# A change to a kernel

A Trainium2 kernel in Tile. Each change is traced through the code before it is run; then its result is given, and at the end why.

## The inputs

From the reference program:

~~~python
D_MODEL = 1024
BATCH = 1
SEQ = 256
DEPTH = 2
MIX_WIDTH = D_MODEL
CONV_WIDTH = MIX_WIDTH // 2
CONV_GROUPS = 4
CONV_WIN = 31
DN_WIDTH = MIX_WIDTH - CONV_WIDTH
DN_HEADS = 4
DN_HEAD_DIM = DN_WIDTH // DN_HEADS
SHORT_CONV = 4
CHUNK = 64
D_FF_DENSE = 2816
N_EXPERTS = 8
TOP_K = 2
D_FF_EXPERT = 3584
N_DENSE = (DEPTH + 1) // 2
N_MOE = DEPTH // 2
DEEPNORM_ALPHA = (2 * DEPTH) ** 0.25
DEEPNORM_BETA = (8 * DEPTH) ** -0.25
LN_EPS = 1e-5
RMS_EPS = 1e-6
L2_EPS = 1e-6
IN_SIZES = (CONV_WIDTH, CONV_WIDTH, DN_WIDTH, DN_WIDTH, DN_WIDTH, DN_WIDTH, DN_HEADS, DN_HEADS)
IN_COLS = sum(IN_SIZES)
IN_SPLITS = tuple(int(s) for s in np.cumsum(IN_SIZES)[:-1])
kernel_name = "hybrid_conformer_deltanet_deepnorm_moe"
_drawn_inputs = setup_inputs
def setup_inputs(seed: int = 0) -> dict:
    key = jax.random.key(seed)
    ks = jax.random.split(key, 24)
    f32 = jnp.float32
    nrm = lambda k, shape, scale: jax.random.normal(k, shape, f32) * scale
    dt = jnp.exp(jax.random.uniform(ks[8], (DEPTH, DN_HEADS), f32, np.log(1e-3), np.log(1e-1)))
    return {
        "x": nrm(ks[0], (BATCH, SEQ, D_MODEL), 1.0),
        "w_in": nrm(ks[1], (DEPTH, D_MODEL, IN_COLS), D_MODEL ** -0.5),
        "conv_dw_w": nrm(ks[2], (DEPTH, CONV_WIN, CONV_WIDTH), CONV_WIN ** -0.5),
        "conv_dw_b": nrm(ks[3], (DEPTH, CONV_WIDTH), 0.02),
        "conv_ln_g": 1.0 + nrm(ks[4], (DEPTH, CONV_WIDTH), 0.02),
        "conv_ln_b": nrm(ks[5], (DEPTH, CONV_WIDTH), 0.02),
        "short_conv_w": nrm(ks[6], (DEPTH, SHORT_CONV, 3 * DN_WIDTH), SHORT_CONV ** -0.5),
        "a_log": jnp.log(jax.random.uniform(ks[7], (DEPTH, DN_HEADS), f32, 1.0, 16.0)),
        "dt_bias": dt + jnp.log(-jnp.expm1(-dt)),
        "out_norm_g": 1.0 + nrm(ks[9], (DEPTH, DN_HEAD_DIM), 0.02),
        "w_out": nrm(ks[10], (DEPTH, MIX_WIDTH, D_MODEL), MIX_WIDTH ** -0.5 * DEEPNORM_BETA),
        "ln_mix_g": 1.0 + nrm(ks[11], (DEPTH, D_MODEL), 0.02),
        "ln_mix_b": nrm(ks[12], (DEPTH, D_MODEL), 0.02),
        "ffn_w_gate": nrm(ks[13], (N_DENSE, D_MODEL, D_FF_DENSE), D_MODEL ** -0.5),
        "ffn_w_up": nrm(ks[14], (N_DENSE, D_MODEL, D_FF_DENSE), D_MODEL ** -0.5),
        "ffn_w_down": nrm(ks[15], (N_DENSE, D_FF_DENSE, D_MODEL), D_FF_DENSE ** -0.5 * DEEPNORM_BETA),
        "router_w": nrm(ks[16], (N_MOE, D_MODEL, N_EXPERTS), D_MODEL ** -0.5),
        "moe_w_gate": nrm(ks[17], (N_MOE, N_EXPERTS, D_MODEL, D_FF_EXPERT), D_MODEL ** -0.5),
        "moe_w_up": nrm(ks[18], (N_MOE, N_EXPERTS, D_MODEL, D_FF_EXPERT), D_MODEL ** -0.5),
        "moe_w_down": nrm(ks[19], (N_MOE, N_EXPERTS, D_FF_EXPERT, D_MODEL), D_FF_EXPERT ** -0.5 * DEEPNORM_BETA),
        "ln_ffn_g": 1.0 + nrm(ks[20], (DEPTH, D_MODEL), 0.02),
        "ln_ffn_b": nrm(ks[21], (DEPTH, D_MODEL), 0.02),
    }
def setup_inputs(seed=0):
    import zlib
    import numpy as np
    out = dict(_drawn_inputs(seed))
    spreads = {}
    factors = {'conv_dw_b': 4.045, 'conv_ln_g': 5.105, 'conv_ln_b': 5.693, 'out_norm_g': 8.0}
    for name, (base, spread) in spreads.items():
        noise = np.random.default_rng([zlib.crc32(name.encode()), seed]).standard_normal(out[name].shape)
        drawn = base * np.exp(spread * noise) if base else spread * noise
        out[name] = __import__('jax').numpy.asarray(drawn.astype(out[name].dtype))
    for name, factor in factors.items():
        out[name] = (out[name] * factor).astype(out[name].dtype)
    return out
~~~

## The kernel

This version passes the check below. Parts that the changes do not touch are left out, as marked.

~~~python
from contextlib import ExitStack
import concourse.bass as bass
import concourse.tile as tile
from concourse import mybir
from concourse._compat import with_exitstack
F32 = mybir.dt.float32
F32R = mybir.dt.float32r
BF16 = mybir.dt.bfloat16
I32 = mybir.dt.int32
U32 = mybir.dt.uint32
AF = mybir.ActivationFunctionType
OP = mybir.AluOpType
PSUM = bass.MemoryType.PSUM
P = 128
T = 256
D = 1024
KD = 8
NH = 4
CT = 4
CW = 31
NE = 8
FF = 2816
FE = 3584
ALPHA = 4.0 ** 0.25
LEVELS = (16, 32, 64)
NPOOL = ((12, 11), (12, 11))
ORDER = (('k', 'log', 'v', 'kk', 'q', 'c0', 'inv', 'c1'), ('k', 'log', 'v', 'kk', 'inv', 'q', 'c0', 'c1'))
GROUPS = {"c0": (0, 1), "c1": (2, 3), "k": (4, 5), "q": (6, 7), "v": (8, 9)}
LO = ('NNNMMMNNMDMMNNDD', 'NMNNNNNNDDMNNNDD')
DN_FIRST = True
RAW_BUFS = 7
RAW2 = 7
HL_BUFS = 4
C_ID, C_TRIU, C_STRIU, C_IOTA, C_NEGA, C_NEGL, C_MASK = 0, 128, 256, 384, 512, 640, 768
C_B16 = C_MASK + 128 * len(LEVELS)
C_M16, C_EYE4, C_N = C_B16 + 128, C_B16 + 256, C_B16 + 384
S_DWW, S_DWB, S_LNG, S_LNB, S_SCW, S_ALOG, S_DTB = 0, 124, 128, 132, 136, 184, 188
S_N = 192
@with_exitstack
def tile_hybrid_trunk(ctx: ExitStack, tc: tile.TileContext, A: dict, out: bass.AP, stop=None):
    nc = tc.nc
    pe, act, dve, pool = nc.tensor, nc.scalar, nc.vector, nc.gpsimd
    const = ctx.enter_context(tc.tile_pool(name="const", bufs=1))
    mixers = ExitStack()
    ctx.callback(mixers.close)
    mconst = mixers.enter_context(tc.tile_pool(name="mconst", bufs=1, side="right"))
    stream = ctx.enter_context(tc.tile_pool(name="stream", bufs=2))
    acts = ctx.enter_context(tc.tile_pool(name="acts", bufs=1))
    tiny = ctx.enter_context(tc.tile_pool(name="tiny", bufs=2))
    banks = ctx.enter_context(tc.tile_pool(name="banks", bufs=1, space=PSUM))
    class Psum:
        def __init__(self, **use):
            self.use = use
        def tile(self, shape, dt, name):
            tag = self.use[name]
            return banks.tile(shape, dt, name=name, tag=tag, bufs=4 if tag == "a" else 2)
    ones = const.tile([P, P], F32, name="ones")
    dve.memset(ones, 1.0)
    hold = {}
    xT = stream.tile([P, KD, T], F32, name="xT", tag="raw", bufs=RAW_BUFS)
    for i in range(2):
        nc.sync.dma_start(xT[:, 4 * i:4 * i + 4], A["xt"][:, 4 * i:4 * i + 4])
    cst = stream.tile([P, C_N], F32, name="cst", tag="raw", bufs=RAW_BUFS)
    small = mconst.tile([P, 2, S_N], F32, name="small")
    wlog = stream.tile([P, 3, KD, NE], F32, name="wlog", tag="raw", bufs=RAW_BUFS)
    xs = acts.tile([P, 2, D], F32, name="xs")
    ong = mconst.tile([P, 2, P], F32, name="ong")
    ahead = []
    def fetch(g):
        raw = stream.tile([P, 2048], F32, name="raw", bufs=RAW_BUFS)
        nc.sync.dma_start(raw, A["win"][0, g])
        ahead.append(raw)
# ... lines 73 to 82 left out
    keep = const.tile([P, 4, P], F32, name="keep")
    dve.tensor_copy(keep, cst[:, 0:4 * P].rearrange("p (a c) -> p a c", a=4))
    ident, triu, striu, iota = [keep[:, i] for i in range(4)]
    maskb = mconst.tile([P, len(LEVELS) + 3, P], BF16, name="maskb")
# ... lines 87 to 89 left out
    ident_a = const.tile([P, P], F32, name="ident_a")
    dve.tensor_scalar(ident_a, ident, ALPHA, None, op0=OP.mult)
    identb = mconst.tile([P, P], BF16, name="identb")
    dve.tensor_copy(identb, ident)
    negm = mconst.tile([P, 2, NH, P], BF16, name="negm")
    for i, c in enumerate((C_NEGA, C_NEGL)):
        dve.tensor_copy(negm[:, i], cst[:, c:c + P][:, None, :].to_broadcast([P, NH, P]))
    xTh = acts.tile([P, KD, T], F32R, name="xTh")
    xTl = acts.tile([P, KD, T], F32R, name="xTl")
# ... lines 99 to 103 left out
    def split_small(name, src, shape):
        h = mconst.tile(shape, F32R, name=name + "h")
        l = mconst.tile(shape, F32R, name=name + "l")
        dve.tensor_copy(h, src)
        dve.tensor_tensor(l, src, h.bitcast(F32), op=OP.subtract)
        return h, l
    wlh, wll = split_small("wlog", wlog[:, 0:2], [P, 2, KD, NE])
    rwt = const.tile([P, KD, NE], F32, name="rwt")
# ... lines 112 to 115 left out
    nega = mconst.tile([P, 2, NH], F32, name="nega")
    act.activation(nega, small[:, :, S_ALOG:S_ALOG + NH], AF.Exp)
    dve.tensor_scalar(nega, nega, -2.0, None, op0=OP.mult)
    def load_w(ap):
        n = hold.get("count", 0)
        hold["count"] = n + 1
        if n < len(ahead):
            return ahead[n]
        if "extra" in hold and n % (RAW_BUFS + RAW2) >= RAW_BUFS:
            raw = hold["extra"].tile([P, 2048], F32, name="raw2", bufs=RAW2)
        else:
            raw = stream.tile([P, 2048], F32, name="raw", bufs=RAW_BUFS)
        nc.sync.dma_start(raw, ap)
        return raw
    def split_half(raw, i, eng):
        eng = pool if eng == "P" else dve
        hi = stream.tile([P, 1024], F32R, name="whi", bufs=HL_BUFS)
        low = stream.tile([P, 1024], F32R, name="wlo", bufs=HL_BUFS)
        src = raw[:, i * 1024:(i + 1) * 1024]
        act.activation(hi, src, AF.Copy)
        eng.tensor_tensor(low, src, hi.bitcast(F32), op=OP.subtract)
        return hi, low
    def halves(ap, eng):
        raw = load_w(ap)
        for i in range(2):
            if eng == "N" or (eng == "M" and i):
                yield i, raw[:, i * 1024:(i + 1) * 1024], None
            else:
                yield i, *split_half(raw, i, eng)
    def stats(parts):
        st = tiny.tile([P, 2, 6], F32, name="ln_st")
        for n, p in enumerate(parts):
            dve.bn_stats(st[:, n], p)
        mv = tiny.tile([P, 2], F32, name="ln_mv")
        dve.bn_aggr(mv, st[:, 0:len(parts)])
        v = tiny.tile([P, 1], F32, name="ln_v")
        w = tiny.tile([P, 1], F32, name="ln_w")
        y = tiny.tile([P, 1], F32, name="ln_y")
        t = tiny.tile([P, 1], F32, name="ln_t")
# ... lines 155 to 158 left out
        for _ in range(3):
# ... lines 160 to 162 left out
    def rsqrt(v, n, tag):
        y = tiny.tile([P, n], F32, name="rs_y" + tag)
        t = tiny.tile([P, n], F32, name="rs_t" + tag)
        dve.tensor_scalar(t.bitcast(I32), v.bitcast(I32), 1, None, op0=OP.logical_shift_right)
        dve.tensor_scalar(y.bitcast(I32), t.bitcast(I32), -1.0, float(0x5F3759DF), op0=OP.mult, op1=OP.add)
        for _ in range(3):
            dve.tensor_tensor(t, y, y, op=OP.mult)
            dve.scalar_tensor_tensor(t, t, -0.5, v, op0=OP.mult, op1=OP.mult)
            dve.scalar_tensor_tensor(y, t, 1.5, y, op0=OP.add, op1=OP.mult)
        return y
    def prod3(ps, ah, al, bh, bl, start, stop):
        pe.matmul(ps, ah, bh, start=start, stop=False, skip_group_check=True)
        pe.matmul(ps, ah, bl, start=False, stop=False, skip_group_check=True)
        pe.matmul(ps, al, bh, start=False, stop=stop, skip_group_check=True)
    def prodw(ps, xh, xl, xf, wh, wl, start, stop, weights_still=False):
        if wl is None:
            a, b = (wh, xf) if weights_still else (xf, wh)
            pe.matmul(ps, a, b, start=start, stop=stop, skip_group_check=True)
        elif weights_still:
            prod3(ps, wh, wl, xh, xl, start, stop)
        else:
            prod3(ps, xh, xl, wh, wl, start, stop)
    def load_gb(g, b, l, own=None):
        if own is None:
            t = stream.tile([P, 2, D], F32, name="lngb", tag="raw", bufs=RAW_BUFS)
        else:
            t = own.tile([P, 2, D], F32, name="lngb", tag="raw2", bufs=RAW2)
        for i, s in enumerate((g, b)):
            nc.sync.dma_start(t[:, i], bass.AP(tensor=s.tensor, offset=s.offset + l * D, ap=[[0, P], [1, D]]))
        return t
    def residual(tb, rs):
        for n in range(2):
            pe.matmul(rs[n], ident_a, xs[:, tb, n * 512:(n + 1) * 512], start=True, stop=False, skip_group_check=True)
    def ln_apply(tb, rs, gb):
        mean, rstd = stats(rs)
        hs = [slice(hf * 512, (hf + 1) * 512) for hf in range(2)]
        for hf in range(2):
            dve.scalar_tensor_tensor(xs[:, tb, hs[hf]], rs[hf], mean, gb[:, 0, hs[hf]], op0=OP.subtract, op1=OP.mult)
        for hf in range(2):
            dve.scalar_tensor_tensor(xs[:, tb, hs[hf]], xs[:, tb, hs[hf]], rstd, gb[:, 1, hs[hf]], op0=OP.mult, op1=OP.add)
    def ln_out(acc, gb):
        st = tiny.tile([P, 2, 2, 6], F32, name="lo_st")
        mv = tiny.tile([P, 2, 2], F32, name="lo_mv")
        v = tiny.tile([P, 2], F32, name="lo_v")
        hs = [slice(hf * 512, (hf + 1) * 512) for hf in range(2)]
        for hf in range(2):
            for tb in range(2):
                dve.bn_stats(st[:, tb, hf], acc[:, tb, hs[hf]])
        for tb in range(2):
            dve.bn_aggr(mv[:, tb], st[:, tb])
        dve.tensor_scalar(v, mv[:, :, 1], 1e-5, None, op0=OP.add)
        rstd = rsqrt(v, 2, "o")
        for tb in range(2):
            for h in hs:
                dve.scalar_tensor_tensor(acc[:, tb, h], acc[:, tb, h], mv[:, tb, 0:1], gb[:, 0, h], op0=OP.subtract, op1=OP.mult)
        for tb in range(2):
            for h in hs:
                dve.scalar_tensor_tensor(acc[:, tb, h], acc[:, tb, h], rstd[:, tb:tb + 1], gb[:, 1, h], op0=OP.mult, op1=OP.add)
                nc.sync.dma_start(out[tb][:, h], acc[:, tb, h])
    def ln_turn(tb, psum, split=True, whole=None):
        for hf in range(2):
            pt = psum.tile([P, 4, P], F32, name="tr")
            for k in range(4):
                pe.transpose(pt[:, k], xs[:, tb, (hf * 4 + k) * P:(hf * 4 + k + 1) * P], ident)
            dst = (slice(None), slice(hf * 4, hf * 4 + 4), slice(tb * P, tb * P + P))
            if not split:
                if hf:
                    dve.tensor_copy(hold["xTf"][dst], pt)
                else:
                    act.activation(hold["xTf"][dst], pt, AF.Copy)
                continue
            act.activation(xTh[dst], pt, AF.Copy)
            if whole is not None:
                act.activation(whole[dst], pt, AF.Copy)
            dve.tensor_tensor(xTl[dst], pt, xTh[dst].bitcast(F32), op=OP.subtract)
    def rowlogits(pl_, psum, wh, wl, name):
        pl = psum.tile([NE, T], F32, name="sm")
        for k in range(KD):
            prod3(pl, wh[:, k], wl[:, k], xTh[:, k], xTl[:, k], k == 0, k == KD - 1)
        ls = pl_.tile([NE, T], F32, name=name + "_ls")
        dve.tensor_copy(ls, pl)
        pt = psum.tile([P, 2, NE], F32, name="sm")
        for tb in range(2):
            pe.transpose(pt[:, tb], ls[:, tb * P:(tb + 1) * P], ident[:NE, :NE])
        lg = pl_.tile([P, 2, NE], F32, name=name + "_lg")
        dve.tensor_copy(lg, pt)
        return lg
    def mixer(l):
        with ExitStack() as late:
            mb = late.enter_context(tc.tile_pool(name="mixb", bufs=1, side="right"))
            early = ExitStack()
            ma = early.enter_context(tc.tile_pool(name="mixa", bufs=1))
            class mx:
                @staticmethod
                def tile(shape, dt, name, tag=None, bufs=1):
                    tag = tag or name
                    return (mb if tag in ("Lm", "kT", "vT", "cv", "cp") else ma).tile(shape, dt, name=name, tag=tag, bufs=bufs)
            psum = Psum(sm="a", tr="a", mm="b", ca="c")
            sm_ = small[:, l]
            NI = 2 * NH
            def bc(m, n=NI):
                return m[:, None, :].to_broadcast([P, n, P])
            def inproj(g):
                pp = psum.tile([P, 2, T], F32, name="mm")
                for hf, hi, lo in halves(A["win"][l, g], LO[l][g]):
                    for m in range(2):
                        for kk in range(4):
                            k, c = 4 * hf + kk, slice(kk * 256 + m * P, kk * 256 + (m + 1) * P)
                            prodw(pp[:, m], xTh[:, k], xTl[:, k], hold["xF"][:, k], hi[:, c], lo if lo is None else lo[:, c],
                                  k == 0 and m == 0, k == KD - 1, True)
                return pp
            hp = mx.tile([P, CT, T + CW - 1], F32, name="hp")
            dve.memset(hp[:, :, 0:CW - 1], 0.0)
            def glu(half, g):
                pg = inproj(g)
                sg = mx.tile([P, 2, T], F32, name="sg", tag="scacc", bufs=3)
                act.activation(sg, pg, AF.Tanh, scale=0.5)
                pv = inproj(g + 1)
                dve.scalar_tensor_tensor(hp[:, 2 * half:2 * half + 2, CW - 1:], sg, 1.0, pv, op0=OP.add, op1=OP.mult)
            def shortconv(g, base, dst):
                for half in range(2):
                    acc = mx.tile([P, 2, T], F32, name="scacc", bufs=3)
# ... lines 285 to 292 left out
                    th = mx.tile([P, 2, T], F32, name="th", tag="scacc", bufs=3)
                    act.activation(th, acc, AF.Tanh)
                    dve.scalar_tensor_tensor(dst[:, 2 * half:2 * half + 2], th, 1.0, acc, op0=OP.add, op1=OP.mult)
            def logit_chain():
                lg = rowlogits(mx, psum, wlh[:, l], wll[:, l], "lg")
                eb = mx.tile([P, 2, NH], F32, name="eb")
                ab = mx.tile([P, 2, NH], F32, name="ab")
                ax = mx.tile([P, 2, NH], F32, name="ax")
                ea = mx.tile([P, 2, NH], F32, name="ea")
# ... lines 302 to 305 left out
                beta = mx.tile([P, 2, NH], F32, name="beta")
                dve.tensor_scalar(beta, eb, 1.0, None, op0=OP.add)
                dve.reciprocal(beta, beta)
                z, z2, sp = [mx.tile([P, 2, NH], F32, name=n) for n in ("z", "z2", "sp")]
# ... lines 310 to 319 left out
                gg = mx.tile([P, 2, NH], F32, name="gg")
                dve.tensor_tensor(gg, sp, nega[:, l][:, None, :].to_broadcast([P, 2, NH]), op=OP.mult)
                pgc = psum.tile([P, 2, 2, NH], F32, name="sm")
                pe.matmul(pgc[:, 0], triu, gg, start=True, stop=True)
                pe.matmul(pgc[:, 1], ones, gg, start=True, stop=True)
                gc = mx.tile([P, 2, 2, NH], F32, name="gc")
                dve.tensor_copy(gc, pgc)
                ng = mx.tile([P, 2, NH], F32, name="ng")
                dve.tensor_scalar(ng, pgc[:, 0], -1.0, None, op0=OP.mult)
                return beta, gc[:, 0], ng, gc[:, 1]
            kT = mx.tile([P, NH, T], F32, name="kT")
            qT = mx.tile([P, NH, T], F32, name="qT")
            vT = mx.tile([P, NH, T], F32, name="vT")
            L = mx.tile([P, 2, NH, P], F32, name="L")
            ssk = mx.tile([P, 2, NH], F32, name="ssk")
            r2, rb, sc = [mx.tile([P, 2, NH], F32, name=n) for n in ("r2", "rb", "sc")]
            Dm = mx.tile([P, NI, P], F32, name="Dm")
            Em = mx.tile([P, NI, P], F32, name="Em")
            Lf = L.rearrange("p a h c -> p (a h) c")
            def decay(dst, tb, which, col, bias):
                pd = psum.tile([P, NH, P], F32, name="sm")
                pe.matmul(pd, identb, negm[:, which], start=True, stop=False)
                for h in range(NH):
                    pe.matmul(pd[:, h], col[:, tb, h:h + 1].to_broadcast([P, P]), ident, start=False, stop=(h == NH - 1))
                for h in range(NH):
                    act.activation(dst[:, h], pd[:, h], AF.Exp, bias=bias[:, tb, h:h + 1])
            st = {}
            def logits():
                st["log"] = logit_chain()
            def keys():
                beta, gcum, ng, _ = st["log"]
                junk = mx.tile([P, NH, P], F32, name="junk", tag="dec", bufs=2)
                pks = []
                for tb in range(2):
                    ts = slice(tb * P, (tb + 1) * P)
                    decay(L[:, tb], tb, 1, ng, gcum)
                    pk = psum.tile([P, NH, P], F32, name="sm")
# ... lines 357 to 365 left out
            def inverse():
                Lx = mx.tile([P, NI, P], F32, name="X")
                dve.tensor_tensor(Lx, Lf, bc(m16), op=OP.mult)
                Lp = mx.tile([P, 16, NI], F32, name="Lp")
                dve.tensor_reduce(Lp.rearrange("p j i -> p i j"), Lx.rearrange("p i (b j) -> p i j b", j=16),
                                  axis=mybir.AxisListType.X, op=OP.add)
                Ld = mx.tile([P, 16, NI, 4], F32, name="Ld", tag="dec", bufs=2)
                dve.tensor_copy(Ld, Lp[:, :, :, None].to_broadcast([P, 16, NI, 4]))
                W = mx.tile([P, 16, 2, 16], F32, name="W", tag="dec", bufs=2)
                dve.transpose(W.rearrange("p j b r -> p (j b r)"), Ld.rearrange("p j i x -> p (j i x)"))
                Tt = mx.tile([P, 4, 2, 16], F32, name="Tt")
                dve.tensor_copy(Tt, eye4.rearrange("p (n b r) -> p n b r", n=4, b=2))
                tm = mx.tile([P, 4, 2, 16], F32, name="tm")
# ... lines 379 to 383 left out
                Dt = mx.tile([P, 4, 32], F32, name="Dt")
                dve.transpose(Dt.rearrange("p n x -> p (n x)"), Tt.rearrange("p n b r -> p (n b r)"))
                Dp = mx.tile([P, NI, 16], F32, name="Dp")
# ... lines 387 to 389 left out
                for tb in range(2):
                    pt = psum.tile([P, NH, P], F32, name="sm")
# ... lines 392 to 394 left out
                for lev in range(3):
                    last = lev == 2
                    Lm = mx.tile([P, NI, P], F32, name="Lm", bufs=2)
                    pool.tensor_tensor(Lm, Lf, bc(mask[lev]), op=OP.mult)
                    X = mx.tile([P, NI, P], F32, name="X")
                    for tb in range(2):
                        hs = range(tb * NH, (tb + 1) * NH)
                        hsl = slice(tb * NH, (tb + 1) * NH)
                        px = psum.tile([P, NH, P], F32, name="sm")
# ... lines 404 to 406 left out
                        pe_ = psum.tile([P, NH, P], F32, name="sm")
# ... lines 408 to 410 left out
                        if not last:
                            pd = psum.tile([P, NH, P], F32, name="sm")
# ... lines 413 to 422 left out
            attnT = mx.tile([P, 2, NH, P], F32, name="attnT", tag="L")
            for tb in range(2):
                ts = slice(tb * P, (tb + 1) * P)
                decay(attnT[:, tb], tb, 0, gcum, ng)
                pk = psum.tile([P, NH, P], F32, name="sm")
# ... lines 428 to 430 left out
            peg = psum.tile([P, NH, P], F32, name="sm")
            for h in range(NH):
                pe.transpose(peg[:, h], gcum[:, 1, h:h + 1].to_broadcast([P, P]), ident)
            qg = mx.tile([P, NH, P], F32, name="qg")
            act.activation(qg, peg, AF.Exp)
            pool.tensor_tensor(qg, qT[:, :, P:], qg, op=OP.mult)
            bK = mx.tile([P, NH], F32, name="bK")
            dve.tensor_tensor(bK, ng[:, 0], glast[:, 0], op=OP.add)
            sK = mx.tile([P, NH], F32, name="sK")
            act.activation(sK, bK, AF.Exp)
            sB = mx.tile([P, NH], F32, name="sB")
            act.activation(sB, gcum[:, 1], AF.Exp)
            dve.scalar_tensor_tensor(sB, sc[:, 1], -1.0, sB, op0=OP.mult, op1=OP.mult)
            ssq = mx.tile([P, 2, NH], F32, name="ssq")
            junk2 = mx.tile([P, NH, P], F32, name="junk2", tag="dec", bufs=2)
            for tb in range(2):
                pt = psum.tile([P, NH, P], F32, name="sm")
# ... lines 448 to 451 left out
            vb = mx.tile([P, 2, NH, P], F32, name="vb")
            kd = mx.tile([P, NH, P], F32, name="kd")
            for tb in range(2):
                pt = psum.tile([P, NH, P], F32, name="sm")
# ... lines 456 to 458 left out
            pt = psum.tile([P, NH, P], F32, name="sm")
# ... lines 460 to 462 left out
            yTh, yTl = [mx.tile([P, CT, T], F32R, name=n, tag=t) for n, t in (("yTh", "kT"), ("yTl", "vT"))]
            yF = mx.tile([P, CT, T], F32, name="yF", tag="Lm", bufs=2)
            zg = mx.tile([P, 2, NH, P], F32, name="zg", tag="qT")
            def gate_out(tb, po):
                oss = mx.tile([P, NH], F32, name="oss", bufs=2)
                oq = mx.tile([P, NH, P], F32, name="oq", tag="dec", bufs=2)
# ... lines 469 to 472 left out
                o = mx.tile([P, NH, P], F32, name="o", tag="dec", bufs=2)
                pt = psum.tile([P, NH, P], F32, name="sm")
# ... lines 475 to 479 left out
            u = mx.tile([P, 2, NH, P], F32, name="u", tag="Dm")
            SX = mx.tile([P, 2, NH, P], F32, name="SX", tag="X")
            S1, X2 = SX[:, 0], SX[:, 1]
            pu = psum.tile([P, NH, P], F32, name="sm")
# ... lines 484 to 486 left out
            pS = psum.tile([P, NH, P], F32, name="sm")
# ... lines 488 to 490 left out
            px = psum.tile([P, NH, P], F32, name="sm")
# ... lines 492 to 495 left out
            pu = psum.tile([P, NH, P], F32, name="sm")
# ... lines 497 to 499 left out
            pz = [psum.tile([P, NH, P], F32, name="mm") for _ in range(2)]
# ... lines 501 to 511 left out
            po0 = psum.tile([P, NH, P], F32, name="sm")
# ... lines 513 to 515 left out
            po1 = psum.tile([P, NH, P], F32, name="sm")
# ... lines 517 to 520 left out
            cv = mx.tile([P, CT, T], F32, name="cv")
            cp = mx.tile([P, CT, T], F32, name="cp")
            for half in range(2):
                ca = psum.tile([P, 2, T], F32, name="ca")
                cs = slice(2 * half, 2 * half + 2)
                NP = NPOOL[l][half]
                for j in range(CW - NP, CW):
                    pr = cp[:, cs] if j == CW - NP else mx.tile([P, 2, T], F32, name="pr", bufs=2)
# ... lines 529 to 541 left out
            xns = mx.tile([P, 2, CT, P], F32, name="xn", tag="cp")
            for tb in range(2):
                ts = slice(tb * P, (tb + 1) * P)
                pt = psum.tile([P, CT, P], F32, name="ca")
# ... lines 546 to 550 left out
                pt = psum.tile([P, CT, P], F32, name="ca")
# ... lines 552 to 558 left out
            if l:
                hold["extra"] = ctx.enter_context(tc.tile_pool(name="pre", bufs=1))
            py = [psum.tile([P, 512], F32, name=n) for n in ("mm", "mm", "sm", "sm")]
            for tb in range(2):
                residual(tb, py[2 * tb:2 * tb + 2])
            def oproj(k, hi, lo, tb, n):
                ts, c = slice(tb * P, (tb + 1) * P), slice(n * 512, (n + 1) * 512)
                if lo is None:
                    y = (yF if k < CT else cv)[:, k % CT, ts]
                    pe.matmul(py[2 * tb + n], y, hi[:, c], start=False, stop=k == KD - 1, skip_group_check=True)
                else:
                    prod3(py[2 * tb + n], yTh[:, k % CT, ts], yTl[:, k % CT, ts], hi[:, c], lo[:, c], False, k == KD - 1)
# ... lines 571 to 580 left out
            if l:
                hold["xTf"] = acts.tile([P, KD, T], F32, name="xTf", tag="xTh")
            for tb in range(2):
                for n in range(2):
                    for k, hi, lo in tail:
                        oproj(k, hi, lo, tb, n)
                ln_apply(tb, py[2 * tb:2 * tb + 2], gb)
            for tb in range(2):
                ln_turn(tb, psum, split=l == 0)
    def ffn(l):
        with tc.tile_pool(name="ffn", bufs=2) as fx:
            psum = Psum(gu="a", tr="a", yb="b", yc="c")
            NF = FF // P
            hT = {}
            py = []
            def gateup(f):
                pp = psum.tile([P, 2, T], F32, name="gu")
                for hf, hi, lo in halves(A["fgu"][f], "D"):
                    for m in range(2):
                        for kk in range(4):
                            k, c = 4 * hf + kk, slice(kk * 256 + m * P, kk * 256 + (m + 1) * P)
                            prod3(pp[:, m], hi[:, c], lo[:, c], xTh[:, k], xTl[:, k], k == 0 and m == 0, k == KD - 1)
                sg = fx.tile([P, T], F32, name="sg")
                act.activation(sg, pp[:, 0], AF.Silu)
                dve.tensor_tensor(sg, sg, pp[:, 1], op=OP.mult)
                if f % 2 == 0:
                    hT["h"] = fx.tile([P, 2, T], F32R, name="hTh")
                    hT["l"] = fx.tile([P, 2, T], F32R, name="hTl")
                h, lo_ = hT["h"][:, f % 2], hT["l"][:, f % 2]
                act.activation(h, sg, AF.Copy)
                pool.tensor_tensor(lo_, sg, h.bitcast(F32), op=OP.subtract)
                return hT["h"], hT["l"]
            def down(kk, hi, lo, h, lo_, tb, n, last):
                ts, c = slice(tb * P, (tb + 1) * P), slice(n * 512, (n + 1) * 512)
                prod3(py[2 * tb + n], h[:, kk, ts], lo_[:, kk, ts], hi[:, c], lo[:, c], False, last)
            NG = NF // 2
            hs = []
            for g in range(NG):
                gateup(2 * g)
                hs.append(gateup(2 * g + 1))
                if g == 0:
                    py += [psum.tile([P, 512], F32, name=n) for n in ("yc", "yc", "yb", "yb")]
                    for tb in range(2):
                        residual(tb, py[2 * tb:2 * tb + 2])
                if 1 <= g < NG - 1:
                    for kk, hi, lo in halves(A["fdn"][g - 1], "D"):
                        for tb in range(2):
                            for n in range(2):
                                down(kk, hi, lo, *hs[g - 1], tb, n, False)
            tail = [(kk, hi, lo, *hs[g]) for g in (NG - 2, NG - 1) for kk, hi, lo in halves(A["fdn"][g], "D")]
            gb = load_gb(A["ln_ffn_g"], A["ln_ffn_b"], l)
            for tb in range(2):
                for n in range(2):
                    for i, t in enumerate(tail):
                        down(*t, tb, n, i == 3)
                ln_apply(tb, py[2 * tb:2 * tb + 2], gb)
            hold["xF"] = stream.tile([P, KD, T], F32, name="xF", tag="raw", bufs=RAW_BUFS)
            for tb in range(2):
                ln_turn(tb, psum, whole=hold["xF"])
    def moe(l):
        with tc.tile_pool(name="moe", bufs=1) as ex:
            psum = Psum(gu="a", y="b", sm="c")
            xTf = hold["xTf"]
            lg = psum.tile([P, 2, NE], F32, name="sm")
            pp = psum.tile([P, 3, NE], F32, name="sm")
            mx8 = ex.tile([P, 2, 8], F32, name="mx8")
            ix8 = ex.tile([P, 2, 8], U32, name="ix8")
            ixf = ex.tile([P, 2, 2], F32, name="ixf")
            sel2 = ex.tile([P, 2, 2, NE], F32, name="sel2")
            sel = ex.tile([P, 2, NE], F32, name="sel")
            posm = ex.tile([P, 2, NE], F32, name="posm")
            for tb in range(2):
                for k in range(KD):
                    pe.matmul(lg[:, tb], xTf[:, k, tb * P:(tb + 1) * P], rwt[:, k], start=(k == 0), stop=(k == KD - 1))
                dve.max(mx8[:, tb], lg[:, tb])
                dve.max_index(ix8[:, tb], mx8[:, tb], lg[:, tb])
# ... lines 657 to 660 left out
                for j in range(tb):
                    pe.matmul(pp[:, tb], ones, sel[:, j], start=(j == 0), stop=False)
                pe.matmul(pp[:, tb], striu, sel[:, tb], start=(tb == 0), stop=True)
                dve.tensor_scalar(posm[:, tb], sel[:, tb], -1e4, 1e4, op0=OP.mult, op1=OP.add)
                dve.tensor_tensor(posm[:, tb], posm[:, tb], pp[:, tb], op=OP.add)
            dv = ex.tile([P, 2], F32, name="dv")
            gt = ex.tile([P, 2, 2], F32, name="gt")
            comb = ex.tile([P, 2, NE], F32, name="comb")
            cm = ex.tile([P, 2, NE], F32, name="cm")
            cnt = ex.tile([P, 1], F32, name="cnt")
            cnti = ex.tile([P, 1], I32, name="cnti")
            def gates():
                dve.tensor_tensor(dv, mx8[:, :, 1], mx8[:, :, 0], op=OP.subtract)
                act.activation(gt[:, 1], dv, AF.Exp)
                dve.tensor_scalar(gt[:, 0], gt[:, 1], 1.0, None, op0=OP.add)
                dve.reciprocal(gt[:, 0], gt[:, 0])
                dve.tensor_tensor(gt[:, 1], gt[:, 1], gt[:, 0], op=OP.mult)
                dve.tensor_tensor(comb, sel2[:, 0], gt[:, 0][:, :, None].to_broadcast([P, 2, NE]), op=OP.mult)
                dve.tensor_tensor(cm, sel2[:, 1], gt[:, 1][:, :, None].to_broadcast([P, 2, NE]), op=OP.mult)
                dve.tensor_tensor(comb, comb, cm, op=OP.add)
                pe.matmul(pp[:, 2], ones, sel[:, 0], start=True, stop=False)
                pe.matmul(pp[:, 2], ones, sel[:, 1], start=False, stop=True)
                dve.tensor_reduce(cnt, pp[:, 2], axis=mybir.AxisListType.X, op=OP.max)
                dve.tensor_copy(cnti, cnt)
            acc = acts.tile([P, 2, D], F32, name="macc", tag="xTl")
            act.activation(acc, xs, AF.Copy, scale=ALPHA)
            def onehot(e, base):
                pm = ex.tile([P, 2, P], F32, name="pm", bufs=2)
                for tb in range(2):
                    if base:
                        dve.tensor_scalar(pm[:, tb], iota, float(base), posm[:, tb, e:e + 1], op0=OP.add, op1=OP.is_equal)
                    else:
                        dve.tensor_scalar(pm[:, tb], iota, posm[:, tb, e:e + 1], None, op0=OP.is_equal)
                return pm
            def combine(e, pm, py):
                pt = psum.tile([P, 2, P], F32, name="sm")
                for tb in range(2):
                    pe.transpose(pt[:, tb], pm[:, tb], ident)
                pmT = ex.tile([P, 2, P], F32R, name="pmT", bufs=2)
                dve.tensor_copy(pmT, pt)
                ysl = ex.tile([P, 2, D], F32R, name="ysl")
                for n in range(2):
                    ns = slice(n * 512, (n + 1) * 512)
                    act.activation(ysl[:, 0, ns], py[n], AF.Copy)
                    dve.tensor_tensor(ysl[:, 1, ns], py[n], ysl[:, 0, ns].bitcast(F32), op=OP.subtract)
                    for tb in range(2):
                        pc = psum.tile([P, 512], F32, name="sm")
                        for i in range(2):
                            pe.matmul(pc, pmT[:, tb], ysl[:, i, ns], start=(i == 0), stop=(i == 1))
                        dve.scalar_tensor_tensor(acc[:, tb, ns], pc, comb[:, tb, e:e + 1], acc[:, tb, ns], op0=OP.mult, op1=OP.add)
            def dispatch(e):
                pm = onehot(e, 0)
                if e % 2:
                    xe = acts.tile([P, 2, KD, P], F32R, name="xe", tag="xTh")
                else:
                    xe = ex.tile([P, 2, KD, P], F32R, name="xe")
                xh, xl = xe[:, 0], xe[:, 1]
                for hf in range(2):
                    pt = psum.tile([P, 4, P], F32, name="sm")
                    for tb in range(2):
                        for k in range(4):
                            pe.matmul(pt[:, k], xs[:, tb, (hf * 4 + k) * P:(hf * 4 + k + 1) * P], pm[:, tb],
                                      start=(tb == 0 and k == 0), stop=(tb == 1), skip_group_check=True)
                    s = slice(hf * 4, hf * 4 + 4)
                    act.activation(xh[:, s], pt, AF.Copy)
                    dve.tensor_tensor(xl[:, s], pt, xh[:, s].bitcast(F32), op=OP.subtract)
                return pm, xh, xl
            NJ = FE // 512
            def gateup(e, j, xh, xl, between):
                pg = psum.tile([P, 512], F32, name="gu")
                pu = psum.tile([P, 512], F32, name="gu")
                for kh in range(2):
                    if kh:
                        between()
                    for w, pp in (("mg", pg), ("mu", pu)):
                        for hf, hi, lo in halves(A[w][e, j, kh], "D"):
                            for kk in range(2):
                                k, c = kh * 4 + hf * 2 + kk, slice(kk * 512, (kk + 1) * 512)
                                prod3(pp, xh[:, k], xl[:, k], hi[:, c], lo[:, c], k == 0, k == KD - 1)
                h = ex.tile([P, 512], F32, name="h", bufs=2)
                act.activation(h, pg, AF.Silu)
                dve.tensor_tensor(h, h, pu, op=OP.mult)
                return h
            def turn(h):
                pt = psum.tile([P, 4, P], F32, name="sm")
                for k in range(4):
                    pe.transpose(pt[:, k], h[:, k * P:(k + 1) * P], ident)
                hh = ex.tile([P, 4, P], F32R, name="hh", bufs=2)
                hl = ex.tile([P, 4, P], F32R, name="hl", bufs=2)
                act.activation(hh, pt, AF.Copy)
                dve.tensor_tensor(hl, pt, hh.bitcast(F32), op=OP.subtract)
                return hh, hl
            def down(e, j, hh, hl, py):
                for kh in range(2):
                    for kk, hi, lo in halves(A["md"][e, j, kh], "D"):
                        for n in range(2):
                            k, c = kh * 2 + kk, slice(n * 512, (n + 1) * 512)
                            prod3(py[n], hh[:, k], hl[:, k], hi[:, c], lo[:, c], j == 0 and k == 0, j == NJ - 1 and k == 3)
            steps = [(e, j) for e in range(NE) for j in range(NJ)]
            disp, ys = {0: dispatch(0)}, {}
            gates()
            pend = []
            def between():
                if pend:
                    pend[2:] = turn(pend[2])
            def do_down():
                e, j, hh, hl = pend
                if j == 0:
                    ys[e] = [psum.tile([P, 512], F32, name="y") for _ in range(2)]
                down(e, j, hh, hl, ys[e])
                if j == NJ - 1:
                    combine(e, disp[e][0], ys[e])
            for e, j in steps:
                h = gateup(e, j, disp[e][1], disp[e][2], between)
                if j == NJ - 2 and e + 1 < NE:
                    disp[e + 1] = dispatch(e + 1)
                if pend:
                    do_down()
                pend[:] = e, j, h
            between()
            do_down()
# ... lines 782 to 784 left out
            with tc.If(rv > P):
                for e in range(NE):
                    pm = onehot(e, P)
                    xe = ex.tile([P, 2, KD, P], F32, name="xef", tag="xe")[:, 0]
                    for hf in range(2):
                        pt = psum.tile([P, 4, P], F32, name="sm")
                        for k in range(4):
                            for tb in range(2):
                                pe.matmul(pt[:, k], xs[:, tb, (hf * 4 + k) * P:(hf * 4 + k + 1) * P], pm[:, tb], start=(tb == 0), stop=(tb == 1))
                        act.activation(xe[:, hf * 4:hf * 4 + 4], pt, AF.Copy)
                    py = [psum.tile([P, 512], F32, name="y") for _ in range(2)]
                    for j in range(NJ):
                        pg = psum.tile([P, 512], F32, name="gu")
                        pu = psum.tile([P, 512], F32, name="gu")
                        for kh in range(2):
                            for w, pp in (("mg", pg), ("mu", pu)):
                                raw = load_w(A[w][e, j, kh])
                                for kk in range(4):
                                    k = kh * 4 + kk
                                    pe.matmul(pp, xe[:, k], raw[:, kk * 512:(kk + 1) * 512], start=(k == 0), stop=(k == KD - 1))
                        h = ex.tile([P, 512], F32, name="h", bufs=2)
                        act.activation(h, pg, AF.Silu)
                        dve.tensor_tensor(h, h, pu, op=OP.mult)
                        pt = psum.tile([P, 4, P], F32, name="sm")
                        for k in range(4):
                            pe.transpose(pt[:, k], h[:, k * P:(k + 1) * P], ident)
                        hT = ex.tile([P, 4, P], F32, name="hTf", tag="hh", bufs=2)
                        act.activation(hT, pt, AF.Copy)
                        for kh in range(2):
                            raw = load_w(A["md"][e, j, kh])
                            for kk in range(2):
                                for n in range(2):
                                    c = slice(kk * 1024 + n * 512, kk * 1024 + (n + 1) * 512)
                                    pe.matmul(py[n], hT[:, kh * 2 + kk], raw[:, c], start=(j == 0 and kh == 0 and kk == 0),
                                              stop=(j == NJ - 1 and kh == 1 and kk == 1))
                    combine(e, pm, py)
            ln_out(acc, gb)
    def dump():
        for tb in range(2):
            nc.sync.dma_start(out[tb], xs[:, tb])
# ... lines 825 to 835 left out
def layout(inputs):
# ... lines 837 to 840 left out
    A = {}
# ... lines 842 to 860 left out
        A[n] = c(g[s][0].reshape(NE, 2, 4, P, FE // 512, 512).transpose(0, 4, 1, 3, 2, 5).reshape(NE, FE // 512, 2, P, 2048))
    A["md"] = c(g["moe_w_down"][0].reshape(NE, FE // 512, 2, 2, P, D).transpose(0, 1, 2, 4, 3, 5).reshape(NE, FE // 512, 2, P, 2048))
    sm = np.zeros((P, 2, S_N), np.float32)
# ... lines 864 to 872 left out
        A[n] = c(g[n])
# ... lines 874 to 889 left out
def kernel(**inputs):
    import concourse.bacc as bacc
    from concourse.bass_utils import run_bass_kernel_spmd
    arrays = layout(inputs)
    nc = bacc.Bacc("TRN2", target_bir_lowering=False, num_devices=1)
    aps = {n: nc.dram_tensor(n, a.shape, F32, kind="ExternalInput").ap() for n, a in arrays.items()}
    out = nc.dram_tensor("out", (2, P, D), F32, kind="ExternalOutput").ap()
    with tile.TileContext(nc) as tc:
        tile_hybrid_trunk(tc, aps, out)
    r = run_bass_kernel_spmd(nc, [arrays], core_ids=[0])
    return r.results[0]["out"].reshape(1, T, D)
~~~

## The check

Each version is built for the chip and then run in the instruction-level simulator with its race detector on. The run must end, and the outputs must be finite and agree with the reference within bounds. A version can fail by a data race, a semaphore race, a deadlock, NaN or inf, wrong values, a read of memory that it has not written, or a refusal by the build. The simulator fills memory that was never written with NaN and refuses most reads of bytes that still belong to an earlier tile. Tile gives a tile its slot at its first write; tiles of one tag take their slots in the order in which the code first writes them, while other ready work may be reordered; a deadlock over slots is found when the kernel is built. The race detector takes semaphore waits and drains, with what follows from them, as order. Queue order serves between TensorE's matmuls and transposes, except in the row-tile case below; on another engine it does not order a compute instruction's write after an earlier compute instruction's read, whatever the distance. It also counts as data races, when nothing orders them, two engines on one PSUM bank and 32-partition quadrant, reads included; two matmuls from different row tiles of one tiling mode into one bank and quadrant; and two Pool instructions in which different Q7 cores both read or both write the same 16 partitions, the cores being counted from each operand's start partition. A wait on an engine's compute instruction covers its earlier compute instructions. Most reads of SBUF or PSUM bytes last written under another tensor's name are refused, padding included.

## Change 1, to the kernel above

~~~diff
--- before.py
+++ after.py
@@ -585,8 +585,9 @@
                     for k, hi, lo in tail:
                         oproj(k, hi, lo, tb, n)
                 ln_apply(tb, py[2 * tb:2 * tb + 2], gb)
-            for tb in range(2):
-                ln_turn(tb, psum, split=l == 0)
+            if not l:
+                for tb in range(2):
+                    ln_turn(tb, psum)
     def ffn(l):
         with tc.tile_pool(name="ffn", bufs=2) as fx:
             psum = Psum(gu="a", tr="a", yb="b", yc="c")
@@ -639,7 +640,7 @@
                 ln_turn(tb, psum, whole=hold["xF"])
     def moe(l):
         with tc.tile_pool(name="moe", bufs=1) as ex:
-            psum = Psum(gu="a", y="b", sm="c")
+            psum = Psum(gu="a", tr="a", y="b", sm="c")
             xTf = hold["xTf"]
             lg = psum.tile([P, 2, NE], F32, name="sm")
             pp = psum.tile([P, 3, NE], F32, name="sm")
@@ -649,7 +650,10 @@
             sel2 = ex.tile([P, 2, 2, NE], F32, name="sel2")
             sel = ex.tile([P, 2, NE], F32, name="sel")
             posm = ex.tile([P, 2, NE], F32, name="posm")
-            for tb in range(2):
+            pm0 = ex.tile([P, 2, P], F32, name="pm", bufs=2)
+            pt0 = []
+            for tb in range(2):
+                ln_turn(tb, psum, split=False)
                 for k in range(KD):
                     pe.matmul(lg[:, tb], xTf[:, k, tb * P:(tb + 1) * P], rwt[:, k], start=(k == 0), stop=(k == KD - 1))
                 dve.max(mx8[:, tb], lg[:, tb])
@@ -663,6 +667,13 @@
                 pe.matmul(pp[:, tb], striu, sel[:, tb], start=(tb == 0), stop=True)
                 dve.tensor_scalar(posm[:, tb], sel[:, tb], -1e4, 1e4, op0=OP.mult, op1=OP.add)
                 dve.tensor_tensor(posm[:, tb], posm[:, tb], pp[:, tb], op=OP.add)
+                dve.tensor_scalar(pm0[:, tb], iota, posm[:, tb, 0:1], None, op0=OP.is_equal)
+                for hf in range(2):
+                    if tb == 0:
+                        pt0.append(psum.tile([P, 4, P], F32, name="gu"))
+                    for k in range(4):
+                        pe.matmul(pt0[hf][:, k], xs[:, tb, (hf * 4 + k) * P:(hf * 4 + k + 1) * P], pm0[:, tb],
+                                  start=(tb == 0 and k == 0), stop=(tb == 1), skip_group_check=True)
             dv = ex.tile([P, 2], F32, name="dv")
             gt = ex.tile([P, 2, 2], F32, name="gt")
             comb = ex.tile([P, 2, NE], F32, name="comb")
@@ -683,7 +694,6 @@
                 dve.tensor_reduce(cnt, pp[:, 2], axis=mybir.AxisListType.X, op=OP.max)
                 dve.tensor_copy(cnti, cnt)
             acc = acts.tile([P, 2, D], F32, name="macc", tag="xTl")
-            act.activation(acc, xs, AF.Copy, scale=ALPHA)
             def onehot(e, base):
                 pm = ex.tile([P, 2, P], F32, name="pm", bufs=2)
                 for tb in range(2):
@@ -692,8 +702,8 @@
                     else:
                         dve.tensor_scalar(pm[:, tb], iota, posm[:, tb, e:e + 1], None, op0=OP.is_equal)
                 return pm
-            def combine(e, pm, py):
-                pt = psum.tile([P, 2, P], F32, name="sm")
+            def combine(e, pm, py, tag="sm"):
+                pt = psum.tile([P, 2, P], F32, name=tag)
                 for tb in range(2):
                     pe.transpose(pt[:, tb], pm[:, tb], ident)
                 pmT = ex.tile([P, 2, P], F32R, name="pmT", bufs=2)
@@ -704,20 +714,23 @@
                     act.activation(ysl[:, 0, ns], py[n], AF.Copy)
                     dve.tensor_tensor(ysl[:, 1, ns], py[n], ysl[:, 0, ns].bitcast(F32), op=OP.subtract)
                     for tb in range(2):
-                        pc = psum.tile([P, 512], F32, name="sm")
+                        pc = psum.tile([P, 512], F32, name=tag)
                         for i in range(2):
                             pe.matmul(pc, pmT[:, tb], ysl[:, i, ns], start=(i == 0), stop=(i == 1))
                         dve.scalar_tensor_tensor(acc[:, tb, ns], pc, comb[:, tb, e:e + 1], acc[:, tb, ns], op0=OP.mult, op1=OP.add)
+            xe0 = ex.tile([P, 4, P], F32, name="xe0", tag="h", bufs=2)
             def dispatch(e):
-                pm = onehot(e, 0)
+                pm = onehot(e, 0) if e else pm0
                 if e % 2:
                     xe = acts.tile([P, 2, KD, P], F32R, name="xe", tag="xTh")
                 else:
                     xe = ex.tile([P, 2, KD, P], F32R, name="xe")
                 xh, xl = xe[:, 0], xe[:, 1]
+                if not e:
+                    act.activation(xe0, pt0[0], AF.Copy)
                 for hf in range(2):
-                    pt = psum.tile([P, 4, P], F32, name="sm")
-                    for tb in range(2):
+                    pt = psum.tile([P, 4, P], F32, name="sm") if e else pt0[hf]
+                    for tb in range(2) if e else ():
                         for k in range(4):
                             pe.matmul(pt[:, k], xs[:, tb, (hf * 4 + k) * P:(hf * 4 + k + 1) * P], pm[:, tb],
                                       start=(tb == 0 and k == 0), stop=(tb == 1), skip_group_check=True)
@@ -733,10 +746,10 @@
                     if kh:
                         between()
                     for w, pp in (("mg", pg), ("mu", pu)):
-                        for hf, hi, lo in halves(A[w][e, j, kh], "D"):
+                        for hf, hi, lo in halves(A[w][e, j, kh], "D" if e or j or kh else "N"):
                             for kk in range(2):
                                 k, c = kh * 4 + hf * 2 + kk, slice(kk * 512, (kk + 1) * 512)
-                                prod3(pp, xh[:, k], xl[:, k], hi[:, c], lo[:, c], k == 0, k == KD - 1)
+                                prodw(pp, xh[:, k], xl[:, k], xe0[:, k % 4], hi[:, c], lo if lo is None else lo[:, c], k == 0, k == KD - 1)
                 h = ex.tile([P, 512], F32, name="h", bufs=2)
                 act.activation(h, pg, AF.Silu)
                 dve.tensor_tensor(h, h, pu, op=OP.mult)
@@ -752,14 +765,14 @@
                 return hh, hl
             def down(e, j, hh, hl, py):
                 for kh in range(2):
-                    for kk, hi, lo in halves(A["md"][e, j, kh], "D"):
+                    for kk, hi, lo in ahead_md[2 * kh:2 * kh + 2] or halves(A["md"][e, j, kh], "D"):
                         for n in range(2):
                             k, c = kh * 2 + kk, slice(n * 512, (n + 1) * 512)
                             prod3(py[n], hh[:, k], hl[:, k], hi[:, c], lo[:, c], j == 0 and k == 0, j == NJ - 1 and k == 3)
             steps = [(e, j) for e in range(NE) for j in range(NJ)]
             disp, ys = {0: dispatch(0)}, {}
             gates()
-            pend = []
+            pend, ahead_md = [], []
             def between():
                 if pend:
                     pend[2:] = turn(pend[2])
@@ -772,13 +785,15 @@
                     combine(e, disp[e][0], ys[e])
             for e, j in steps:
                 h = gateup(e, j, disp[e][1], disp[e][2], between)
+                if not (e or j):
+                    act.activation(acc, xs, AF.Copy, scale=ALPHA)
                 if j == NJ - 2 and e + 1 < NE:
                     disp[e + 1] = dispatch(e + 1)
                 if pend:
                     do_down()
                 pend[:] = e, j, h
-            between()
-            do_down()
+            for kh in range(2):
+                ahead_md += halves(A["md"][NE - 1, NJ - 1, kh], "D")
             gb = load_gb(A["ln_ffn_g"], A["ln_ffn_b"], l, hold["extra"])
             del hold["extra"]
             rv = nc.values_load(cnti[0:1, 0:1], min_val=0, max_val=T)
@@ -787,12 +802,12 @@
                     pm = onehot(e, P)
                     xe = ex.tile([P, 2, KD, P], F32, name="xef", tag="xe")[:, 0]
                     for hf in range(2):
-                        pt = psum.tile([P, 4, P], F32, name="sm")
+                        pt = psum.tile([P, 4, P], F32, name="gu")
                         for k in range(4):
                             for tb in range(2):
                                 pe.matmul(pt[:, k], xs[:, tb, (hf * 4 + k) * P:(hf * 4 + k + 1) * P], pm[:, tb], start=(tb == 0), stop=(tb == 1))
                         act.activation(xe[:, hf * 4:hf * 4 + 4], pt, AF.Copy)
-                    py = [psum.tile([P, 512], F32, name="y") for _ in range(2)]
+                    py = [psum.tile([P, 512], F32, name="sm") for _ in range(2)]
                     for j in range(NJ):
                         pg = psum.tile([P, 512], F32, name="gu")
                         pu = psum.tile([P, 512], F32, name="gu")
@@ -802,10 +817,10 @@
                                 for kk in range(4):
                                     k = kh * 4 + kk
                                     pe.matmul(pp, xe[:, k], raw[:, kk * 512:(kk + 1) * 512], start=(k == 0), stop=(k == KD - 1))
-                        h = ex.tile([P, 512], F32, name="h", bufs=2)
+                        h = ex.tile([P, 512], F32, name="hx", tag="h", bufs=2)
                         act.activation(h, pg, AF.Silu)
                         dve.tensor_tensor(h, h, pu, op=OP.mult)
-                        pt = psum.tile([P, 4, P], F32, name="sm")
+                        pt = psum.tile([P, 4, P], F32, name="gu")
                         for k in range(4):
                             pe.transpose(pt[:, k], h[:, k * P:(k + 1) * P], ident)
                         hT = ex.tile([P, 4, P], F32, name="hTf", tag="hh", bufs=2)
@@ -817,7 +832,9 @@
                                     c = slice(kk * 1024 + n * 512, kk * 1024 + (n + 1) * 512)
                                     pe.matmul(py[n], hT[:, kh * 2 + kk], raw[:, c], start=(j == 0 and kh == 0 and kk == 0),
                                               stop=(j == NJ - 1 and kh == 1 and kk == 1))
-                    combine(e, pm, py)
+                    combine(e, pm, py, "gu")
+            between()
+            do_down()
             ln_out(acc, gb)
     def dump():
         for tb in range(2):
~~~

### Trace

1. The hunks, in order.
- Mixer end: `ln_turn` runs only for l=0; the l=1 turn moves into `moe`.
- `Psum` in `moe` gains `tr="a"` (4 slots, shared with "gu").
- Routing loop: adds `pm0` (tag "pm", 2 slots), list `pt0`, and `ln_turn(tb, psum, split=False)` per tb.
- Same loop: `pm0[:, tb]` and expert 0's gather matmuls into two "gu" tiles `pt0[0..1]`.
- The initial write of `acc` (tag "xTl") moves behind step (0,0).
- `combine` takes a PSUM name.
- `xe0` [P,4,P] F32 under tag "h" (2 slots); `dispatch(0)` uses `pm0`, `pt0`.
- `gateup` uses raw weights with `xe0` for e=j=kh=0.
- `down` takes `ahead_md`, four split halves (tags whi/wlo, 4 slots; raw/raw2) made before the If.
- The last `between(); do_down()` moves behind `tc.If`.
- Inside the If: `pt` to "gu", `py` to "sm", `h` renamed `hx` under tag "h", `combine(..., "gu")`.

2. `xTf` and tag "a" in the routing loop. `hold["xTf"]` is made in mixer(1); `ln_turn(tb)` writes columns tb*128 to tb*128+127 for k 0..3 and 4..7 before `lg[:, tb]` reads them. Tag "a" writes in order: tr, tr (tb 0), pt0[0], pt0[1], tr, tr (tb 1). The mixer's `py[2]`, `py[3]` ("sm" maps to "a" there) are released after `ln_apply(1)`, which depends on nothing in `moe`. Each tr tile is released by its single copy. At most two pt0 and two tr tiles are live: four, equal to the slot count. pt0 is released by the `xh`/`xl` writes of `dispatch(0)`, before `pg`, `pu` of step (0,0) need it.

3. `pt0` flags. The tile is 4×128×4 = 2048 B, one bank. Only tb=0, k=0 has `start=True`; it clears the bank's bits, k=1..3 overwrite, tb=1 adds. The transposes in between target other tiles, hence other banks. Sums are correct.

4. `pp` and `lg` in "sm". Their matmul lines are unchanged. `pm0[:, tb]` reads `posm[:, tb, 0:1]` one line after its final write. `pm0` takes the slot that `onehot(0, 0)` took before; `combine(0)` at step (1,0) frees it before `dispatch(2)` at step (1,5).

5. `xe0`. Written by `act.activation(xe0, pt0[0], AF.Copy)`, holding k 0..3. For kh=0, k = hf*2+kk runs 0..3, so `xe0[:, k % 4]` is the right block. `halves(..., "N")` yields `raw[:, i*1024:(i+1)*1024]` and None; `prodw` then issues `pe.matmul(ps, xf, wh)` with stationary `xe0[:, k]` [128,128] and moving [128,512], both F32 in SBUF. `start` is set at k=0; kh=1 continues with `prod3`, start false. Size 2048 B equals `h`. Tag "h": xe0 slot A, h(0,0) slot B, h(0,1) needs A, freed once the kh=0 matmuls of step (0,0) finish. No cycle there.

6. `acc`. First write is after `gateup(0,0)`; first read is `combine(0)` at step (1,0). `xTl`'s last readers lie in mixer(1), so the tag's single slot is free. The order holds.

7. State at the end of the step loop. After step (7,6): `pend = [7, 6, h]`, with h(7,6) written in tag "h" and unread until `between()` behind the If: one of two slots held. `ys[7]` holds both "y" slots; the If no longer uses "y". `disp[7][0]`, the `pm` of expert 7, is read by `combine(7)` behind the If: one of two "pm" slots held. `ahead_md` holds 4 whi and 4 wlo tiles, HL_BUFS = 4, all slots. Their predecessors are the md halves of step (7,5), already consumed by `do_down` in the loop, so the four splits can complete before the If.

8. Does the If body need a tag that is fully held? It calls `load_w` and never `split_half`, so whi/wlo are untouched. `del hold["extra"]` sends loads to tag "raw" (7 slots); the two md raws are released by their splits. `gb` sits in "raw2". "pm": one free slot; `pm` of trip e is released by the transposes in `combine(e)`, and trip e+1's `pm` write waits only for those, which precede it. "h": one free slot; `hx` at j is read by four transposes, and `hx` at j+1 waits on them; they precede the j+1 matmuls in program order and need nothing from j+1. "hh": hh(7,5) was consumed in the loop, both slots free. "xe": last user `dispatch(6)`, long released. Each single-slot chain runs forward only.

9. PSUM inside the If. `py` takes both "c" slots from j=0 to its reads in `combine`. Earlier "c" tiles: `pp` is last read in `gates()`, the turn(7,5) tile by its `hh`/`hl` writes, both before the If. Nothing else in the body uses "sm": `pt`, `pg`, `pu`, `pc` all map to "a". Per j: pg, pu, pt, three live of four. In `combine`: `pt` is freed by the `pmT` copy, four `pc` tiles are each freed by one `scalar_tensor_tensor`. `py[n]` is read before `pc`, and trip e+1's `py` waits on those reads only. Slot counts suffice for e=0, e=3 and e=7 alike.

10. Behind the If. `between()` turns h(7,6) using "sm", free again. `do_down` has j=6, so no new `ys`; `ahead_md[0:2]` gives kk 0,1 of kh=0, `[2:4]` of kh=1, built from `A["md"][7, 6, kh]`: k = 0..3 match. `ahead_md += halves(...)` exhausts each generator; the list was empty during the loop, so `or` fell to `halves` there. The accumulation in `ys[7]` continues with start false; its two banks are touched by nothing in the If, so the written bits survive whether the branch runs or not. `combine(7)` adds to `acc` after the If's additions; only the order of additions changes.

11. Space and engines. No new SBUF tag appears; `xe0`, `hx`, `pm0` fit existing slot sizes. PSUM stays 4+2+2 = 8 banks. `xe0` adds a ScalarE read of `pt0[0]` beside VectorE's `xl` read; both are accesses to one tile, and same-bank pairs of two engines within a tile are serialized by Tile. No manual semaphore is added or removed; all waits are generated.

12. Weighing. Every tag used in the If keeps at least one free slot, every new read has an earlier writer under its own name, and the arithmetic is equivalent. The riskiest point is the set of tiles held across the If while the body shares their tags ("pm", "h"); it is closed by the single-slot chains of step 8 and by `py = [psum.tile([P, 512], F32, name="sm") ...]`, which keeps the body off "y". A slot deadlock at build remains the residual risk. The version is expected to pass.

Verdict before the run: it passes the check (chance of passing: 77 in 100).

### Result

The version deadlocked.

~~~text
DeadlockException: Deadlock detected!
Tile pm_13328 (needed by I-13327, BassTileConditionalBlock from kernel.py::800) is waiting for a slot of tag 'pm' (without tag= or offset=, a tile's tag is its name) of pool 'moe' (bufs=2); only 1 of that tag's slots is held (by pm_12024), but this control-flow block can't start until as many are free as its body uses.
If the tiles on a line above must be live at the same time, raise bufs= for their tag or give some of them another tag.
  line 914, in kernel: with tile.TileContext(nc) as tc:
~~~

## Trying a fix

The message says that the block of `tc.If(rv > P)` may start only when as many "pm" slots are free as its body uses, while `pm_12024` holds one of the two. The body makes eight one-hots through `onehot(e, P)`, so it uses both. The held tile is `disp[7][0]`: the change moved the last `do_down()` behind the If, and its `combine` still reads that tile. The block waits for a reader that stands behind it. Step 7 found the holding; steps 7 and 8 wrongly took one free slot as enough. Tag "h" has the same slip: h(7,6) waits for the moved `between()`, and `hx` is made seven times a trip. The body therefore needs slots nothing holds: "xTh", last read by `gateup(7, 6)`, and both "hl", read by the previous `down`. They cost no space and keep the deferral.

~~~diff
--- before.py
+++ after.py
@@ -696,5 +696,8 @@
             acc = acts.tile([P, 2, D], F32, name="macc", tag="xTl")
             def onehot(e, base):
-                pm = ex.tile([P, 2, P], F32, name="pm", bufs=2)
+                if base:
+                    pm = acts.tile([P, 2, P], F32, name="pmx", tag="xTh")
+                else:
+                    pm = ex.tile([P, 2, P], F32, name="pm", bufs=2)
                 for tb in range(2):
                     if base:
@@ -818,5 +821,5 @@
                                     k = kh * 4 + kk
                                     pe.matmul(pp, xe[:, k], raw[:, kk * 512:(kk + 1) * 512], start=(k == 0), stop=(k == KD - 1))
-                        h = ex.tile([P, 512], F32, name="hx", tag="h", bufs=2)
+                        h = ex.tile([P, 512], F32, name="hx", tag="hl", bufs=2)
                         act.activation(h, pg, AF.Silu)
                         dve.tensor_tensor(h, h, pu, op=OP.mult)
~~~

The body now uses neither "pm" nor "h". The 1024 B one-hot fits the 8192 B slot of "xTh", and `hx` matches the 2048 B of "hl"; `hl` of the deferred turn is written only behind the block. One "xTh" slot serves, since `combine` reads each one-hot before the next trip writes. The body's other tags have no earlier tile still waiting for a reader behind the If. The remaining risk is a hidden fault from the early routing or `xe0`. Chance of passing: 85 in 100.

The patched version passed the check.

The run confirms that the build now orders the block and that the outputs hold in the simulator; the patched version was not run on a chip. The patch cures the fault and keeps the deferral. It gives up the body's second one-hot slot. The "hl" hunk was not tested alone, so the stall over "h" is not proven. "Steps 7 and 8 wrongly took one free slot as enough" is false of step 7: it only counts "one of two "pm" slots held", and step 8 draws that conclusion.

## Why change 1 failed

In the passing kernel `between()` and `do_down()` ran before `tc.If(rv > P)`, so no "pm" or "h" tile had a reader behind the block and both slots of each tag were free on entry.

On a chip. The build stops while the instructions are being ordered, so no program exists and nothing reaches a chip.

The trace in hindsight. Step 7 had the fact. Step 8 then asked only whether the body needs "a tag that is fully held", and closed with ""pm": one free slot" and "Each single-slot chain runs forward only". It assumed without checking that `tc.If` can start with one free slot of a tag, as straight-line code can.

The code showed the warning sign: after the change `do_down()` stands behind the If, while `onehot(e, P)` still draws on the same two-slot tag 8 times.

Step 8's closing of "h" rests on the same assumption and is likely false too; no run tested it alone. Step 12 named "pm" and "h" as the riskiest point, then dismissed them by step 8. The patched version leaves the readers behind the If where the change put them and takes only the body off both tags, and it passed. The slot counts of steps 9 and 10 hold on recount.

To carry over. When a change moves a tile's last reader behind a `tc.If`, list the tags held across the block and check whether the body allocates from them. The block needs as many free slots on entry as its body uses, so one free slot of two did not suffice for a tag allocated repeatedly inside.
